# A change to a kernel

A Trainium2 kernel in raw Bass. Each change is traced through the code before it is run; then its result is given, and at the end why.

## The inputs

From the reference program:

~~~python
D_MODEL = 1024
BATCH = 1
SEQ = 256
DEPTH = 2
CHUNK = 64
N_MEM = 256
N_BRANCH = 5
BRANCH_WIDTH = D_MODEL // 2
N_HEADS = 4
HEAD_DIM = BRANCH_WIDTH // N_HEADS
SB_BLOCK = 128
GMLP_BLOCK = 128
GM_GROUPS = 4
CONV_WIDTH = 4
ROPE_BASE = 10000.0
EPS = 1e-6
_first_inputs = first_inputs
_narrow_inputs = first_inputs
XA_HEADS = 4
XA_HD = D_MODEL // XA_HEADS
W_A = D_MODEL
H_A = 8
HD_A = W_A // H_A
CONV_A = 4
C_RG = 8.0
W_B = D_MODEL // 2
POOL_WINDOWS = (2, 4, 8, 16)
G_B = len(POOL_WINDOWS)
HD_B = W_B // G_B
IN_AB = 2 * W_A + W_B
OUT_AB = W_A + W_B
CONV_C = 31
D_FF = 3 * D_MODEL
CONV_F = 3
N_EVEN = (DEPTH + 1) // 2
N_ODD = DEPTH // 2
_drawn_inputs = setup_inputs
def setup_inputs(seed=0):
    out = dict(first_inputs(seed))
    for name, value in second_inputs(seed + 1).items():
        if name != "x":
            out[name + "_2"] = value
    return out
def setup_inputs(seed=0):
    import zlib
    import numpy as np
    out = dict(_drawn_inputs(seed))
    spreads = {}
    factors = {'ab_norm_2': 6.898,
     'a_conv_b_2': 4.79,
     'a_gate_x_b_2': 8.0,
     'a_gate_a_b_2': 8.0,
     'b_group_b_2': 8.0,
     'c_norm_2': 25.709,
     'c_b_pw1_2': 47.451,
     'c_dw_b_2': 36.162,
     'c_ln_g_2': 33.012,
     'c_ln_b_2': 64.0,
     'c_b_pw2_2': 52.904,
     'xa_norm_2': 8.0,
     'xa_mem_norm_2': 8.0,
     'f_norm_2': 4.029,
     'f_dw_b_2': 8.0,
     'final_norm_2': 7.738}
    for name, (base, spread) in spreads.items():
        noise = np.random.default_rng([zlib.crc32(name.encode()), seed]).standard_normal(out[name].shape)
        drawn = base * np.exp(spread * noise) if base else spread * noise
        out[name] = jnp.asarray(drawn.astype(out[name].dtype))
    for name, factor in factors.items():
        out[name] = (out[name] * factor).astype(out[name].dtype)
    return out
~~~

## The kernel

This version passes the check below. Parts that the changes do not touch are left out, as marked.

~~~python
import concourse.bass as bass
import numpy as np
from concourse import mybir
from contextlib import ExitStack
F32 = mybir.dt.float32
F32R = mybir.dt.float32r
I32 = mybir.dt.int32
ACT = mybir.ActivationFunctionType
ALU = mybir.AluOpType
AX = mybir.AxisListType
P = 128
S, D = 256, 1024
NT, KD = S // P, D // P
DEPTH = 2
W = D // 2
H, HD = 4, P
# ... lines 17 to 40 left out
    for at, inner, valid, other in ((C_LKM, -1.0, 0.0, -1.0), (C_NB, 0.0, -BIG, 0.0)):
# ... lines 42 to 48 left out
        at = C_DEC + 2 * P * h
# ... lines 50 to 54 left out
def windows():
    t = np.arange(1, S + 1)
    return np.tile(np.concatenate([1.0 / np.minimum(t, 2 ** (g + 1)) for g in range(4)]).astype(np.float32), (P, 1))
# ... lines 58 to 75 left out
    def at(self, name, stage=None):
        return self.known[stage or self.stage, name] if self.known else 1
# ... lines 78 to 83 left out
def build(nc, A, out, known):
    kn = known or [None] * 4
    now = [None]
    PC, SC, VC, GC = (Count(kn[i], now) for i in range(4))
    ctx = ExitStack()
    with ctx:
# ... lines 90 to 96 left out
        memT = sb("mem_features", [P, KD, S])
# ... lines 98 to 109 left out
        cols = sb("vector_columns", [P, 104])
# ... lines 111 to 123 left out
        mem_rstd = [st[:, 11, t:t + 1] for t in range(NT)]
        ps = [ctx.enter_context(nc.psum_tensor(f"bank{i}", [P, 512], F32)) for i in range(BANKS)]
        pe_done, act_done, vec_done, pool_done = (sem(n) for n in ("pe_done", "act_done", "vec_done", "pool_done"))
        raw_full = [sem(f"raw{i}_full") for i in range(RAW)]
        hi_done, lo_done = sem("hi_done"), sem("lo_done")
        ident_in, const_in, x0_in, x1_in, mem_in = (sem(n) for n in ("ident_in", "const_in", "x0_in", "x1_in", "mem_in"))
        cols_in, pos_in, bif_in, cols2_in, mem2_in = (sem(n) for n in ("cols_in", "pos_in", "bif_in", "cols2_in", "mem2_in"))
        brow_in, win_in, ws_in, out_done = (sem(n) for n in ("brow_in", "win_in", "ws_in", "out_done"))
        memT_in = [sem(f"memT{i}_in") for i in range(3)]
        mem2T_in, first_in, first_hi = (sem(n) for n in ("mem2T_in", "first_in", "first_hi"))
        def sec(i, n=1):
            return arena[:, i:i + n, :].rearrange("p a n -> p (a n)")
        def tok(i):
            return arena[:, i, :].rearrange("p (t n) -> p t n", t=NT)
        def tok4(i):
            return arena[:, i, :].rearrange("p (t h n) -> p t h n", t=NT, h=H)
        def feat(i, n=1):
            return sec(i, n).rearrange("p (j s) -> p j s", s=S)
        def featr(i, n=1):
            return arr[:, i:i + n, :].rearrange("p a (j s) -> p (a j) s", s=S)
        def rows_of(i, n=2):
            return sec(i, n).rearrange("p (t n) -> p t n", t=NT)
        def con(at, n=P):
# ... lines 147 to 152 left out
        junk = wsT[:, :, :].rearrange("p g q -> p (g q)")
# ... lines 154 to 157 left out
        M_HL = {"L0": parts_of(17), "L1": parts_of(13), "X": parts_of(4)}
        Y_HL = [(featr(18), featr(23)), (featr(0), featr(1))]
        YB_HL = (featr(13), featr(14))
        F_HL = [(featr(8), featr(10)), (featr(9), featr(11))]
        MEM_PIECES = ((0, 2), (2, 4), (4, 8))
# ... lines 163 to 180 left out
        for l in range(DEPTH):
            ORDER[f"L{l}"] = (four("mk") + (two("mv") if l == 0 else []) + four("hT") + two("sbq") + four("sbk") + pick("mlif", 0)
                              + two("sbv") + pick("mrs", 0) + two("sbz") + (two("mv") if l else []) + four("sbs") + two("mlq", "mlk") + four("sbw") + two("mlv")
# ... lines 184 to 199 left out
        for stage in ("L0", "L1", "AB", "X0", "F0", "C", "X1", "F1"):
# ... lines 201 to 216 left out
                PLACE[stage, name, i] = b
                last[b] = (stage, name, i)
                touched[b] = len(PLACE)
        def pieces(prev):
# ... lines 221 to 227 stand in the diff
        def halves(b):
            return b[:, :].rearrange("p (j s) -> p j s", j=2)
        def quarters(b):
            return b[:, :].rearrange("p (h n) -> p h n", h=4)
        def weight_order():
            got = []
            def kmaj(name, lead):
                ap = A[name]
# ... lines 236 to 238 left out
            def col(name, lead, c, us=(0, 1, 2, 3)):
                ap = kmaj(name, lead)
                got.extend((True, ap[:, 2 * u:2 * u + 2, c:c + W]) for u in us)
            def quarter(name, lead, c):
                ap = kmaj(name, lead)
                got.extend((True, ap[:, 4 * u:4 * u + 4, c:c + S]) for u in range(2))
# ... lines 245 to 251 left out
            def plain(ap):
                got.append((False, ap))
# ... lines 254 to 259 left out
            for l in range(DEPTH):
# ... lines 261 to 263 left out
                else:
                    ap = kmaj("w_mem_kv", (l,))
                    got.extend((True, ap[:, 4 * u:4 * u + 4, i * S:(i + 1) * S]) for u in range(2) for i in range(2))
# ... lines 267 to 269 left out
                got.append((True, kmaj("w_in", (l,))[:, :, MLI:MLI + 2 * H]))
# ... lines 271 to 278 left out
            def heads(name):
                return A[name][0].rearrange("h i j -> i h j")
# ... lines 281 to 316 left out
            return got
        UNITS = weight_order()
        SPLITS = [n for n, (s, _) in enumerate(UNITS) if s]
        NTH = {n: q for q, n in enumerate(SPLITS)}
# ... lines 321 to 323 left out
        def spread(slot, n):
            return slot.rearrange("p (k n c m) -> p k n c m", k=KD, n=2, c=2)[:, :, n, :, 0:H]
        def gate_columns(n):
            return raw[:, n % RAW, 0:KD * 2 * H].rearrange("p (k c m) -> p k c m", k=KD, c=2)
        def splitter(C, emit):
            def up_to(n):
                while C.split < min(n, len(SPLITS)):
                    emit(C.split, SPLITS[C.split])
                    C.split += 1
            def for_tile(name, i, stage=None):
# ... lines 334 to 336 left out
                up_to(n)
            def past(name, i, more, stage=None):
                if known:
                    up_to(PC.split_at((name, i), stage) + more)
            return up_to, for_tile, past
# ... lines 342 to 361 stand in the diff
                    sp.dma_start(cst[:, 0:P], A["constants"][:, 0:P]).then_inc(ident_in, 16)
                if n == RAW:
                    sp.dma_start(cst[:, P:C_ALL], A["constants"][:, P:C_ALL]).then_inc(const_in, 16)
                if n >= RAW:
                    sp.wait_ge(pe_done, PC.at(n - RAW, "unit"))
                k, m = src.shape[1], src.shape[2]
                dst = raw[:, r, 0:k * m].rearrange("p (k m) -> p k m", k=k)
                if m < 64:
                    with nc.allow_non_contiguous_dma(reason="eight gate columns"):
                        sp.dma_start(dst, src).then_inc(raw_full[r], 16)
                else:
                    sp.dma_start(dst, src).then_inc(raw_full[r], 16)
            sp.wait_ge(vec_done, VC.at("final0", "end"))
            sp.dma_start(out[0][0:P, :], rows_of(0)[:, 0, :]).then_inc(out_done, 16)
            sp.wait_ge(act_done, SC.at("half", "end"))
            sp.dma_start(out[0][P:S, 0:W], rows_of(0)[:, 1, 0:W]).then_inc(out_done, 16)
            sp.wait_ge(vec_done, VC.at("final1", "end"))
            sp.dma_start(out[0][P:S, W:D], rows_of(0)[:, 1, W:D]).then_inc(out_done, 16)
            sp.wait_ge(out_done, 48)
        @block.gpsimd
# ... lines 382 to 387 stand in the diff
            for n, name in enumerate(("b_igate", "b_fgate")):
                for l in range(DEPTH):
                    with nc.allow_non_contiguous_dma(reason="one bias per partition"):
                        pool.dma_start(bif[32 * n:32 * n + H, l:l + 1], A[name][l].rearrange("(h a) -> h a", a=1)).then_inc(bif_in, 16)
            def layer_rows(l):
                for name, o, n in (("norm_post", 0, D), ("gm_ln_g", D, W), ("gm_ln_b", D + W, W)):
                    pool.dma_start(brow[:, o:o + n], A[name][l].rearrange("(a n) -> a n", a=1).to_broadcast([P, n]))\
                        .then_inc(brow_in, 16)
            for l in range(DEPTH):
                GC.enter(f"L{l}")
                if l:
                    pool.wait_ge(pe_done, PC.at(("up4", 3), "L0"))
# ... lines 400 to 406 stand in the diff
                nc.gpsimd.memset(stab.bitcast(F32), 0.0).then_inc(pool_done, GC("stab0"))
                if l == 0:
                    pool.dma_start(cols2[:, :], A["columns_2"]).then_inc(cols2_in, 16)
# ... lines 410 to 415 stand in the diff
            pool.dma_start(sec(17), A["windows"]).then_inc(win_in, 16)
            pool.wait_ge(vec_done, VC.at("res", "L1"))
            pool.dma_start(brow[:, 0:D], A["c_b_pw2_2"].to_broadcast([P, D])).then_inc(brow_in, 16)
            def diagonals(ft, ds):
                for d in ds:
# ... lines 421 to 423 left out
            pool.dma_start(brow[:, D:2 * D], A["final_norm_2"].rearrange("(a d) -> a d", a=1).to_broadcast([P, D]))\
# ... lines 425 to 431 left out
            for n, (ft, d) in enumerate(TAPS):
# ... lines 433 to 446 left out
        def _(act):
            def link(ins, *names):
                ins.then_inc(act_done, SC(*names))
                act.wait_ge(act_done, SC.n)
            def emit(q, n):
                if n == 0:
                    act.wait_ge(first_in, 16)
                    nc.scalar.activation(w_hi[:, 0, 0:W], raw[:, 0, 0:W], ACT.Copy).then_inc(first_hi, 1)
                    act.wait_ge(raw_full[0], 16)
                    nc.scalar.activation(w_hi[:, 0, W:2 * W], raw[:, 0, W:2 * W], ACT.Copy).then_inc(hi_done, 1)
# ... lines 457 to 461 left out
                if w < W:
                    nc.scalar.activation(spread(w_hi[:, q % SPLIT, :], 0), gate_columns(n), ACT.Copy).then_inc(hi_done, 1)
                    return
                nc.scalar.activation(w_hi[:, q % SPLIT, 0:w], raw[:, n % RAW, 0:w], ACT.Copy).then_inc(hi_done, 1)
            up_to, for_tile, past = splitter(SC, emit)
            def filled(name, i=0, more=None):
                if more is None:
                    for_tile(name, i)
                else:
                    past(name, i, more)
                act.wait_ge(pe_done, PC.at((name, i)))
                return bank(SC, name, i)
# ... lines 474 to 476 left out
            def copy(dst, name, i, func=ACT.Copy, *marks, view=None, **kw):
                b = filled(name, i)
                link(nc.scalar.activation(dst, (view(b) if view else b[:, :]), func, **kw), ("free", name, i), *marks)
            def claim(name, i):
                stage, *tile = BEFORE[SC.stage, name, i]
                key = ("free", *tile)
# ... lines 483 to 485 left out
            def part(dst, name, i, *marks):
                link(nc.scalar.activation(dst, halves(filled(name, i)), ACT.Copy), *marks)
            def log_exp_table():
                act.preload_act_table_set("natural_log_exp_and_others")
            def square(src, name, t, n):
                link(nc.scalar.activation(junk, src, ACT.Square, accum_out=st[:, 8, 2 * t + n:2 * t + n + 1]), f"{name}.ss{n}{t}")
            def root(name, t, stage=None):
                act.wait_ge(vec_done, after_vec(f"{'next' if stage else name}.base{t}", stage))
                link(nc.scalar.activation(st[:, 1, t:t + 1], st[:, 8, 2 * t + 1:2 * t + 2], ACT.Ln, scale=1.0 / D,
                                          bias=st[:, 9, t:t + 1]))
                link(nc.scalar.activation(st[:, 1, t:t + 1], st[:, 1, t:t + 1], ACT.Exp, scale=-0.5), f"{name}.rstd{t}")
# ... lines 497 to 504 left out
            def mem_norm(src):
                for t in range(NT):
                    for n in range(2):
                        square(src[:, t, n * 512:(n + 1) * 512], "mem", t, n)
                for t in range(NT):
                    act.wait_ge(vec_done, after_vec(f"mem.base{t}"))
                    link(nc.scalar.activation(mem_rstd[t], st[:, 8, 2 * t + 1:2 * t + 2], ACT.Ln, scale=1.0 / D, bias=st[:, 9, t:t + 1]))
                    link(nc.scalar.activation(mem_rstd[t], mem_rstd[t], ACT.Exp, scale=-0.5), f"mem.rstd{t}")
# ... lines 513 to 521 left out
            def gains(col, c):
                for i in range(4):
                    b = halves(filled("hT", i, ahead(SC, i)))
                    for j in range(2):
                        k = 2 * i + j
                        link(nc.scalar.activation(h_hi[:, k, :], b[:, j, :], ACT.Copy, scale=c[:, col + k:col + k + 1]),
                             f"h_hi{k}")
            def mem_gains(dst, col, c, of):
                act.wait_ge(vec_done, after_vec("memn", of))
                for k in range(KD):
                    link(nc.scalar.activation(dst[0][:, k, :], memT[:, k, :], ACT.Copy, scale=c[:, col + k:col + k + 1]),
                         f"n_hi{k}")
            def rms(name, n):
                act.wait_ge(vec_done, after_vec(name + ".ms"))
                link(nc.scalar.activation(st[:, 1, 0:n], st[:, 0, 0:n], ACT.Ln))
                link(nc.scalar.activation(st[:, 1, 0:n], st[:, 1, 0:n], ACT.Exp, scale=-0.5), name + ".rstd")
            def layer(l):
                SC.enter(f"L{l}")
# ... lines 540 to 557 stand in the diff
                if l:
                    for_tile("mk", 3)
                for i in range(2):
                    copy(feat(0)[:, 2 * i:2 * i + 2, :], "sbq", i, ACT.Copy, f"sbq{i}", view=halves, scale=HD ** -0.5)
                for_tile("sbk", 3)
                log_exp_table()
                act.wait_ge(vec_done, after_vec("mlf"))
# ... lines 565 to 579 stand in the diff
                    for t in range(NT):
                        copy(tok(5)[:, t, :], "mv", t, ACT.Copy, f"mv{t}")
                sbr = sec(13, 2)
                log_exp_table()
                if l:
                    act.wait_ge(cols2_in, 16)
                    link(nc.scalar.activation(lam[:, 0, :], cols2[:, COL_AB + 64:COL_AB + 72], ACT.Abs))
                    link(nc.scalar.activation(lam[:, 0, :], lam[:, 0, :], ACT.Exp, scale=-1.0))
                    link(nc.scalar.activation(lam[:, 0, :], lam[:, 0, :], ACT.Ln, bias=1.0), "lam.ln")
                for h in range(H):
# ... lines 590 to 592 left out
                    link(nc.scalar.activation(e, e, ACT.Exp, scale=-1.0))
                    link(nc.scalar.activation(e, e, ACT.Ln, bias=1.0), f"sbln{h}")
                def taps(n, name, s):
                    for i in range(2):
                        b = halves(filled(name, i))
                        for j in range(2):
                            ft = 2 * i + j
                            c = 52 * l + 16 + 16 * n + 12 + ft
                            link(nc.scalar.activation(feat(s)[:, ft, :], b[:, j, :], ACT.Copy, scale=cols[:, c:c + 1]),
# ... lines 602 to 608 left out
                for t in range(NT):
                    copy(values_one(t)[:, :, 0:HD], "mlv", t, ACT.Copy, view=quarters)
                    link(nc.scalar.activation(values_one(t)[:, :, HD:HD + 1], ones[:, 0:H].unsqueeze(2), ACT.Copy), f"mlv{t}")
                b = filled("mle")
                link(nc.scalar.activation(st[:, 2, :], b[:, 0:8], ACT.Exp))
                link(nc.scalar.activation(st[:, 3, :], b[:, 8:16], ACT.Copy), ("free", "mle", 0), "mlem")
                mlr = sec(15, 2)
                for h in range(H):
# ... lines 617 to 619 left out
                    link(nc.scalar.activation(mlr[:, o + S:o + TRI], b[:, S:TRI], ACT.Exp, bias=st[:, 3, H + h:H + h + 1]),
                         ("free", "mld", h), f"mld{h}")
# ... lines 622 to 624 left out
                for t in range(NT):
                    copy(tok(9)[:, t, :], "mlo", t, ACT.Sigmoid)
                for t in range(NT):
                    copy(tok(10)[:, t, :], "mlz", t, ACT.Silu, *(["mlz"] if t else []))
                for name, s in (("rtq", 0), ("rtk", 1)):
                    for t in range(NT):
                        copy(tok(s)[:, t, :], name, t, ACT.Copy, f"{name}{t}")
                for i in range(4):
                    b = summed(filled("mly", i))
                    link(nc.scalar.activation(st[:, 3, 2 * i:2 * i + 2].unsqueeze(2), b[:, :, HD:HD + 1], ACT.Abs), f"mln.abs{i}")
# ... lines 635 to 661 left out
                for h in range(H):
                    act.wait_ge(vec_done, after_vec(f"xamax{h}"))
                    b = filled("xas", h)
                    for t in range(NT):
                        link(nc.scalar.activation(pr[:, h * 512 + t * S:h * 512 + (t + 1) * S], b[:, t * S:(t + 1) * S], ACT.Exp,
                                                  scale=HD ** -0.5, bias=st[:, 4, 2 * h + t:2 * h + t + 1],
# ... lines 668 to 710 left out
            for i in range(4):
                b = halves(filled("rec", i))
                for j in range(2):
                    ft = 2 * i + j
                    link(nc.scalar.activation(feat(2, 2)[:, ft, :], b[:, j, :], ACT.Identity,
                                              scale=cols2[:, COL_AB + 8 + 24 + ft:COL_AB + 8 + 25 + ft],
# ... lines 717 to 744 left out
            def cross(l):
# ... lines 746 to 751 left out
                def soft(h):
                    act.wait_ge(vec_done, after_vec(f"max{h}"))
                    b = filled("s", h)
                    for t in range(NT):
                        link(nc.scalar.activation(pr[:, h * 512 + t * S:h * 512 + (t + 1) * S], b[:, t * S:(t + 1) * S], ACT.Exp,
                                                  scale=1.0 / 16, bias=st[:, 4, 2 * h + t:2 * h + t + 1],
# ... lines 758 to 854 left out
            for u in range(4):
                act.wait_ge(vec_done, after_vec(f"xhat{u}"))
                for ft in (2 * u, 2 * u + 1):
                    link(nc.scalar.activation(feat(10, 2)[:, ft, :], feat(8, 2)[:, ft, :], ACT.Silu,
                                              scale=cols2[:, COL_C + 32 + ft:COL_C + 33 + ft], bias=cols2[:, COL_C + 40 + ft:COL_C + 41 + ft]),
# ... lines 860 to 870 left out
        def _(dve):
            def link(ins, *names):
                ins.then_inc(vec_done, VC(*names))
                dve.wait_ge(vec_done, VC.n)
            tt, ts, stt = nc.vector.tensor_tensor, nc.vector.tensor_scalar, nc.vector.scalar_tensor_tensor
# ... lines 876 to 886 left out
            up_to, for_tile, past = splitter(VC, emit)
            def filled(name, i=0, more=None):
                if more is None:
                    for_tile(name, i)
                else:
                    past(name, i, more)
                dve.wait_ge(pe_done, PC.at((name, i)))
                return bank(VC, name, i)
            act_mark = SC.at
            def after_act(name, stage=None):
                up_to(SC.split_at(name, stage))
                return SC.at(name, stage)
            def base(name, t, stage=None):
                dve.wait_ge(act_done, after_act(f"{name}.ss0{t}", stage))
                link(ts(st[:, 9, t:t + 1], st[:, 8, 2 * t:2 * t + 1], 1.0 / D, EPS, ALU.mult, ALU.add), f"{'next' if stage else name}.base{t}")
# ... lines 902 to 915 left out
            def low_part(col, c):
                for i in range(4):
                    b = halves(filled("hT", i, ahead(VC, i)))
                    for j in range(2):
                        k = 2 * i + j
                        dve.wait_ge(act_done, after_act(f"h_hi{k | 1}"))
                        link(stt(h_lo[:, k, :], b[:, j, :], c[:, col + k:col + k + 1], h_hi[:, k, :].bitcast(F32),
                                 ALU.mult, ALU.subtract), *([("free", "hT", i), "h_lo%d" % i] if j else []))
            def both(dst, name, f, more=None):
                b = filled(name, f, more)[:, :].rearrange("p (n s) -> p s n", n=2)
                link(nc.vector.tensor_reduce(dst, b, AX.X, ALU.add), ("free", name, f), f"{name}sum{f}")
# ... lines 927 to 929 left out
            def mem_low(dst, col, c):
                for k in range(KD):
                    dve.wait_ge(act_done, after_act(f"n_hi{k}"))
                    link(stt(dst[1][:, k, :], memT[:, k, :], c[:, col + k:col + k + 1], dst[0][:, k, :].bitcast(F32),
                             ALU.mult, ALU.subtract), *([f"n_lo{k // 2}"] if k % 2 else []))
            def low_of_bank(name, i, hi, lo, waits, *marks):
                b = halves(filled(name, i, 4 if name == "mgT" and i < 2 else None))
                dve.wait_ge(act_done, act_mark(waits) if name == "mgT" and i < 2 else after_act(waits))
                link(tt(lo, b, hi.bitcast(F32), ALU.subtract), ("free", name, i), *marks)
            xn = rows_of(22)
            cosv, sinv = (trig[:, a].unsqueeze(2).to_broadcast([P, NT, H, 64]) for a in range(2))
            def angles():
# ... lines 942 to 946 left out
                for t in range(NT):
                    link(ts(ang[:, t, :], con(C_INV, 64), pos_f[:, t:t + 1], None, ALU.mult))
                MAGIC = 1.5 * 2.0 ** 23
                link(ts(n, ang, float(1 / (2 * np.pi)), MAGIC, ALU.mult, ALU.add))
                link(ts(n, n, MAGIC, None, ALU.subtract))
                c1_ = 6.28125
                c2_ = float(np.float32(np.round((2 * np.pi - c1_) * 2 ** 20) / 2 ** 20))
                c3_ = float(2 * np.pi - c1_ - c2_)
# ... lines 955 to 959 left out
                link(ts(cs[:, 1], r, PI, -PI, ALU.min, ALU.max))
                past("mlif", 0, 6)
                link(ts(r, r, float(np.pi / 2), None, ALU.add))
                link(ts(n, r, float(np.pi), float(-2 * np.pi), ALU.is_gt, ALU.mult))
                link(tt(r, r, n, ALU.add))
                link(ts(cs[:, 0], r, PI, -PI, ALU.min, ALU.max), "trig.in")
            def residual(then):
                for n, t in pieces("X"):
                    if n and not t:
                        for i in range(NT):
                            base("h", i, then)
                        if then == "end":
                            link(tt(rows_of(0)[:, 1, 0:W], xs[:, 1, 0:W], brow[:, D:D + W], ALU.mult), "gained")
                    b = filled("o", 2 * n + t, 2 if n else None)
                    xv = xs[:, t, n * 512:(n + 1) * 512]
                    link(tt(xv, b[:, :], xv, ALU.add), ("free", "o", 2 * n + t), f"res{n}{t}")
            def layer(l):
                VC.enter(f"L{l}")
                if l == 0:
                    link(nc.vector.memset(sec(16)[:, 0:S], 0.0), "warm")
                    hi, lo = M_HL["L0"][:2]
                    dve.wait_ge(cols_in, 16)
# ... lines 982 to 1000 stand in the diff
                    all_of(feat(4), "mk", (2, 3), 2)
                all_of(feat(1), "sbk", range(4), 4)
                b = filled("mlif")
                dve.wait_ge(bif_in, 4 * 16)
                link(ts(gr[:, 0, :], b[32:32 + H, 0:S], bif[32:32 + H, l:l + 1], None, ALU.add))
                link(tt(gr[:, 0, :], b[96:96 + H, 0:S], gr[:, 0, :], ALU.add), "mlf")
                link(ts(gr[:, 2, :], b[0:H, 0:S], bif[0:H, l:l + 1], None, ALU.add))
                link(tt(gr[:, 2, :], b[64:64 + H, 0:S], gr[:, 2, :], ALU.add), ("free", "mlif", 0))
                dve.wait_ge(act_done, after_act("mlf.ln"))
                link(stt(gr[:, 0, :], gr[:, 0, :], 0.0, gr[:, 1, :], ALU.min, ALU.subtract))
                link(ts(gr[:, 1, :], gr[:, 0, :], 0.0, 1.0, ALU.mult, ALU.add))
# ... lines 1012 to 1014 left out
                link(ts(gr[:, 0, :], gr[:, 1, :], -1.0, None, ALU.mult))
                link(tt(gr[:, 3, :], gr[:, 0, :], gr[:, 3, :], ALU.subtract), "mlrows")
                dve.wait_ge(pool_done, GC.at("stab0"))
                link(nc.vector.tensor_copy(stab[0:H, :], gr[:, 0, :]))
                if l == 0:
                    dve.wait_ge(const_in, 16)
                    link(nc.vector.tensor_copy(ident_r[:, :], ident))
# ... lines 1022 to 1030 stand in the diff
                    dve.wait_ge(cols2_in, 16)
                    lc = cols2[:, COL_AB + 64:COL_AB + 72]
                    link(ts(lam[:, 1, :], lc, -1.0, 0.0, ALU.mult, ALU.max))
                    dve.wait_ge(act_done, after_act("lam.ln"))
# ... lines 1035 to 1046 stand in the diff
                    b = bank(VC, "sbs", h)
                    dve.wait_ge(act_done, after_act(f"sbln{h}"))
                    link(stt(e, b[:, 0:TRI], 0.0, e, ALU.max, ALU.add))
                    link(tt(e, e, con(C_LKM, TRI), ALU.mult), f"sblk{h}")
                def conv(n, name, s):
                    for i in range(2):
                        b = halves(filled(name, i))
                        for j in range(2):
                            ft = 2 * i + j
                            dve.wait_ge(act_done, after_act(f"{name}.tap{ft | 1}"))
                            for d in range(1, 4):
                                c = 52 * l + 16 + 16 * n + 4 * (3 - d) + ft
                                y = feat(s)[:, ft, d:S]
                                marks = [("free", name, i)] if d == 3 and j == 1 else []
                                if marks and i == 1:
                                    marks.append(name + ".conv")
                                link(stt(y, b[:, j, 0:S - d], cols[:, c:c + 1], y, ALU.mult, ALU.add), *marks)
                conv(0, "mlq", 11)
                conv(1, "mlk", 12)
                for h in range(H):
# ... lines 1067 to 1072 stand in the diff
                    link(tt(tok(3)[:, t, :], b[:, :], tok(3)[:, t, :], ALU.mult), ("free", "sby", t), f"y0{t}")
                mlr = sec(15, 2)
                for h in range(H):
                    e = mlr[:, h * TRI:(h + 1) * TRI]
                    b = filled("mls", h)
                    dve.wait_ge(act_done, after_act(f"mld{h}"))
                    link(stt(e, b[:, 0:TRI], HD ** -0.5, e, ALU.mult, ALU.mult), f"mlsc{h}", ("free", "mls", h))
# ... lines 1080 to 1091 left out
                dve.wait_ge(act_done, after_act("trig", "L0"))
# ... lines 1093 to 1097 left out
                def head_norm(name, gate):
                    hb = sec(22).rearrange("p (g n) -> p g n", g=8)
                    link(nc.vector.tensor_reduce(st[:, 6, :], hb, AX.X, ALU.add))
                    link(ts(st[:, 6, :], st[:, 6, :], 1.0 / HD, None, ALU.mult))
                    link(tt(hb, hb, st[:, 6, :].unsqueeze(2).to_broadcast([P, 8, HD]), ALU.subtract), name + ".cen")
                    dve.wait_ge(act_done, after_act(name + ".sq"))
                    link(nc.vector.tensor_reduce(st[:, 6, :], sec(9).rearrange("p (g n) -> p g n", g=8), AX.X, ALU.add))
                    link(ts(st[:, 0, :], st[:, 6, :], 1.0 / HD, EPS, ALU.mult, ALU.add), name + ".ms")
                    dve.wait_ge(act_done, after_act(name + ".rstd"))
                    link(tt(hb, hb, st[:, 1, :].unsqueeze(2).to_broadcast([P, 8, HD]), ALU.mult))
                    link(tt(sec(gate), sec(gate), sec(22), ALU.mult), name + ".y")
                for i in range(4):
                    b = summed(filled("mly", i))[:, :, 0:HD]
                    t, h = i // 2, i % 2 * 2
                    link(tt(tok4(22)[:, t, h:h + 2], b, st[:, 2, 2 * i:2 * i + 2].unsqueeze(2).to_broadcast([P, 2, HD]), ALU.mult),
                         ("free", "mly", i))
                dve.wait_ge(pool_done, GC.at("mloz"))
                head_norm("ml", 10)
                for t in range(NT):
                    dve.wait_ge(act_done, after_act(f"gmv{t}"))
                    link(nc.vector.bn_stats(bst[:, 0:6], tok(20)[:, t, :]))
                    link(nc.vector.bn_aggr(st[:, 7, 2 * t:2 * t + 2], bst[:, 0:6]))
                for t in range(NT):
                    link(ts(st[:, 0, t:t + 1], st[:, 7, 2 * t + 1:2 * t + 2], EPS, None, ALU.add), *(["gm.ms"] if t else []))
                for h in range(H):
# ... lines 1123 to 1126 left out
                    link(tt(e[:, S:TRI], b[:, S:TRI], dec[:, 0:P], ALU.mult), f"rtsc{h}", ("free", "rts", h))
                dve.wait_ge(act_done, after_act("gm.rstd"))
                for t in range(NT):
                    link(ts(tok(20)[:, t, :], tok(20)[:, t, :], st[:, 7, 2 * t:2 * t + 1], st[:, 1, t:t + 1], ALU.subtract, ALU.mult))
# ... lines 1131 to 1138 left out
                    link(nc.vector.tensor_copy(tok(22)[:, t, :], b[:, :]), ("free", "rty", t))
# ... lines 1140 to 1157 left out
                def y_low(b):
                    hi, lo = Y_HL[b % 2]
# ... lines 1160 to 1164 left out
                def merge(b, tiles=(0, 1, 2, 3)):
                    g = rows_of(8 if b % 2 == 0 else 19)
                    for i in tiles:
# ... lines 1168 to 1170 left out
                        gv, mv = g[:, t, n * 512:(n + 1) * 512], mg[:, t, n * 512:(n + 1) * 512]
# ... lines 1172 to 1276 left out
            for n in range(2):
                dve.wait_ge(act_done, after_act(f"ya{n}hi"))
# ... lines 1279 to 1308 left out
            def ffn(l):
# ... lines 1310 to 1317 left out
                for j in range(6):
# ... lines 1319 to 1336 left out
                    dve.wait_ge(act_done, after_act(f"h{j}hi"))
# ... lines 1338 to 1367 left out
                    link(nc.vector.tensor_copy(y[:, ft, 0:30], acc[:, j, 0:30]), f"dw{ft}", *([("free", "y", i)] if j else []))
# ... lines 1369 to 1410 left out
        def _(pe):
# ... lines 1412 to 1418 left out
                    key = ("free", *tile)
# ... lines 1420 to 1461 left out
            def proj_T(name, i0=0, src=H_HL, us=ALL, first=True, last=True, hi=None, lo=None):
# ... lines 1463 to 1467 left out
                for u in us:
                    w = unit(2, W, high=bool(lo))
                    ends = last and u == us[-1]
                    if lo:
                        for n in range(2):
                            for kk in range(2):
                                if n == 0:
                                    pe.wait_ge(hi[0], hi[1](2 * u + kk))
# ... lines 1476 to 1488 left out
            def proj_F(name, i0=0, src=H_HL, us=ALL, first=True, last=True, hi=None, lo=None):
# ... lines 1490 to 1495 left out
                for u in us:
                    w = unit(2, W, high=bool(lo))
                    ends = last and u == us[-1]
                    if lo:
                        for n in range(2):
                            for kk in range(2):
                                if n == 0:
                                    pe.wait_ge(hi[0], hi[1](2 * u + kk))
# ... lines 1504 to 1602 left out
            def layer(l):
# ... lines 1604 to 1612 left out
                else:
                    pe.wait_ge(vec_done, VC.at("n_lo3", "L0"))
# ... lines 1615 to 1628 left out
                pe.wait_ge(act_done, SC.at("mem.rstd1"))
# ... lines 1630 to 1888 left out
            def proj_Q(name, q, staged=False):
# ... lines 1890 to 1894 left out
                for u in range(2):
# ... lines 1896 to 1905 left out
                    for j in range(2):
                        for kk in range(4):
                            if staged and j == 0 and kk % 2 == 0:
                                pe.wait_ge(vec_done, features_lo(2 * u + kk // 2))
                            for n, (wp, sp_) in enumerate(passes(w, H_HL)):
# ... lines 1911 to 1942 left out
            proj_T("v", 0, src=M_HL["X"], us=(0, 1), last=False)
            b = begin("var", 0)
            for k in range(KD):
                pe.wait_ge(act_done, SC.at(f"sq{k // 2}"))
                ins = mm(b[:, 0:S], ones, feat(10, 2)[:, k, :], start=k == 0, stop=k == KD - 1)
            end(ins, "var", 0)
            proj_T("v", 0, src=M_HL["X"], us=(2, 3), first=False)
            for n in range(2):
                proj_T("o", 2 * n, **({} if n else dict(hi=(vec_done, lambda k: VC.at(f"c_hi{k // 2}")), lo=lambda u: VC.at(f"c_lo{u}"))))
# ... lines 1952 to 1955 left out
COL_AB, COL_C, COL_F = 0, 80, (376, 496)
_INS = ["x", "mem", "positions", "norm_post", "w_in", "b_igate", "b_fgate", "gm_ln_g",
        "gm_ln_b", "w_mem_kv", "w_up", "w_out", "mem_2", "ab_w_in_2",
        "a_gate_x_w_2", "a_gate_a_w_2", "b_group_w_2", "ab_w_out_2", "c_w_pw1_2",
        "c_w_pw2_2", "c_b_pw2_2", "xa_wq_2", "xa_wk_2", "xa_wv_2", "xa_wo_2", "f_w_up_2", "f_w_down_2", "final_norm_2"]
# ... lines 1961 to 1966 stand in the diff
                         I["a_lambda_2"][0], I["b_group_b_2"][0], I["b_scale_2"][0],
                         I["c_norm_2"][0], I["c_b_pw1_2"][0], I["c_dw_b_2"][0], I["c_ln_g_2"][0], I["c_ln_b_2"][0],
                         I["c_dw_w_2"][0]]
# ... lines 1970 to 1976 stand in the diff
def kernel(**inputs):
    import numpy as _np
    import concourse.bacc as _bacc
    from concourse import mybir as _mybir
    from concourse.bass_utils import run_bass_kernel_spmd as _run
    arrays = {f"in_{n}_dram": _np.ascontiguousarray(inputs[n]) for n in _INS}
    arrays.update((f"in_{n}_dram", v) for n, v in laid_out(_np, inputs).items())
    known, before = None, ()
    while known != before:
        before = known
        nc = _bacc.Bacc("TRN2", target_bir_lowering=False, num_devices=1, dynamic_dma_scratch_size=4096)
        A = {n: nc.dram_tensor(f"in_{n}_dram", arrays[f"in_{n}_dram"].shape,
# ... lines 1989 to 1991 left out
        known = build(nc, A, out, known)
    r = _run(nc, [arrays], core_ids=[0])
    return r.results[0]["out_0_dram"]
~~~

## The check

Each version is built for the chip and then run in the instruction-level simulator with its race detector on. The run must end, and the outputs must be finite and agree with the reference within bounds. A version can fail by a data race, a semaphore race, a deadlock, NaN or inf, wrong values, a read of memory that it has not written, or a refusal by the build. The simulator fills memory that was never written with NaN and refuses most reads of bytes that still belong to an earlier tile. The race detector takes semaphore waits and drains, with what follows from them, as order. Queue order serves between TensorE's matmuls and transposes, except in the row-tile case below; on another engine it does not order a compute instruction's write after an earlier compute instruction's read, whatever the distance. It also counts as data races, when nothing orders them, two engines on one PSUM bank and 32-partition quadrant, reads included; two matmuls from different row tiles of one tiling mode into one bank and quadrant; and two Pool instructions in which different Q7 cores both read or both write the same 16 partitions, the cores being counted from each operand's start partition. A wait on an engine's compute instruction covers its earlier compute instructions. Most reads of SBUF or PSUM bytes last written under another tensor's name are refused, padding included.

## Change 1, to the kernel above

~~~diff
--- before.py
+++ after.py
@@ -221,7 +221,7 @@
             return [(n, t) for t in range(NT) for n in range(2)] if prev[0] == "L" else [(n, t) for n in range(2) for t in range(NT)]
         def ahead(C, i):
             if C.stage == "L0":
-                return (1, 1, 2, 3)[i]
+                return (2, 2, 3, 3)[i]
             return 2 + {"L1": 1, "AB": 1, "X0": 1, "X1": 1, "F0": 2, "C": 2}.get(C.stage, 0)
         def bank(C, name, i=0):
             return ps[PLACE[C.stage, name, i]]
@@ -342,20 +342,21 @@
         block = ctx.enter_context(nc.Block())
         @block.sync
         def _(sp):
-            mT = A["memT"].rearrange("(k p) s -> p k s", p=P)
-            for i, (k0, k1) in enumerate(MEM_PIECES[:2]):
-                sp.dma_start(memT[:, k0:k1, :], mT[:, k0:k1, :]).then_inc(memT_in[i], 16)
+            def mem_piece(i):
+                k0, k1 = MEM_PIECES[i]
+                sp.dma_start(memT[:, k0:k1, :], A["memT"][:, k0:k1, :]).then_inc(memT_in[i], 16)
+            mem_piece(0)
             for n, (split, src) in enumerate(UNITS):
                 r = n % RAW
                 if n == 0:
                     dst = raw[:, 0, 0:W].rearrange("p (k m) -> p k m", k=2)
                     sp.dma_start(dst, src[:, 0:2, :]).then_inc(first_in, 16)
+                    mem_piece(1)
                     dst = raw[:, 0, W:2 * W].rearrange("p (k m) -> p k m", k=2)
                     sp.dma_start(dst, src[:, 2:4, :]).then_inc(raw_full[0], 16)
                     continue
-                if n == 2:
-                    k0, k1 = MEM_PIECES[2]
-                    sp.dma_start(memT[:, k0:k1, :], mT[:, k0:k1, :]).then_inc(memT_in[2], 16)
+                if n == 1:
+                    mem_piece(2)
                 if n == 4:
                     for t, s in enumerate((x0_in, x1_in)):
                         sp.dma_start(xs[:, t, :], A["x"][0][t * P:(t + 1) * P, :]).then_inc(s, 16)
@@ -382,6 +383,7 @@
         def _(pool):
             GC.enter("L0")
             nc.gpsimd.memset(epsc, EPS).then_inc(pool_done, GC("eps"))
+            pool.wait_ge(x1_in, 16)
             pool.dma_start(arena[:, 6:8, :], A["mem"][0].rearrange("(t p) d -> p t d", p=P)).then_inc(mem_in, 16)
             with nc.allow_non_contiguous_dma(reason="one position per partition"):
                 pool.dma_start(pos_i[:, :], A["positions"][0].rearrange("(t p) -> p t", p=P)).then_inc(pos_in, 16)
@@ -400,7 +402,7 @@
                     pool.dma_start(arena[:, 17:19, :], A["mem_2"][0].rearrange("(t p) d -> p t d", p=P)).then_inc(mem2_in, 16)
                     pool.wait_ge(act_done, SC.at("n_hi7", "L0"))
                     pool.wait_ge(vec_done, VC.at("n_lo3", "L0"))
-                    pool.dma_start(memT[:, :, :], A["mem_2T"].rearrange("(k p) s -> p k s", p=P)).then_inc(mem2T_in, 16)
+                    pool.dma_start(memT[:, :, :], A["mem_2T"]).then_inc(mem2T_in, 16)
                     pool.wait_ge(vec_done, VC.at("res", "L0"))
                     layer_rows(1)
                 pool.wait_ge(pe_done, PC.at(("hT", 3)))
@@ -410,6 +412,7 @@
                     pool.wait_ge(pe_done, PC.at(("sbv", 1)))
                     layer_rows(0)
                 pool.wait_ge(act_done, SC.at("mlz"))
+                pool.wait_ge(vec_done, VC.at("memn"))
                 pool.dma_start(wsT[:, :, :], A["gm_wsT"][l]).then_inc(ws_in, 16)
                 nc.gpsimd.tensor_tensor(sec(10), sec(10), sec(9), ALU.mult).then_inc(pool_done, GC("mloz"))
             pool.wait_ge(pe_done, PC.at(("up4", 3), "L1"))
@@ -540,18 +543,27 @@
                 if l == 0:
                     act.dma_start(cols[:, :], A["columns"]).then_inc(cols_in, 16)
                     log_exp_table()
-                    up_to(4)
+                    hi = M_HL["L0"][0]
+                    act.wait_ge(cols_in, 16)
+                    for i, (k0, k1) in enumerate(MEM_PIECES):
+                        up_to(i + 1)
+                        if i == 0:
+                            continue
+                        act.wait_ge(memT_in[i], 16)
+                        for k in range(k0, k1):
+                            link(nc.scalar.activation(hi[:, k, :], memT[:, k, :], ACT.Copy, scale=cols[:, 8 + k:9 + k]), f"m_hi{k}")
+                    up_to(5)
                     act.wait_ge(pool_done, GC.at("eps"))
                     for t, s in enumerate((x0_in, x1_in)):
-                        up_to(4 + 2 * t)
+                        up_to(6 + t)
                         act.wait_ge(s, 16)
                         link(nc.scalar.activation(sec(21), xs[:, t, :], ACT.Square, accum_out=st[:, 8, t:t + 1]))
                         link(nc.scalar.activation(st[:, 1, t:t + 1], st[:, 8, t:t + 1], ACT.Ln, scale=1.0 / D, bias=epsc))
                         link(nc.scalar.activation(st[:, 1, t:t + 1], st[:, 1, t:t + 1], ACT.Exp, scale=-0.5), f"h.rstd{t}")
-                    act.wait_ge(mem_in, 16)
-                    mem_norm(rows_of(6))
+                    up_to(10)
                     for t in range(NT):
-                        copy(tok(5)[:, t, :], "mv", t, ACT.Copy, f"mv{t}", scale=mem_rstd[t])
+                        b = filled("mv", t, 2)
+                        link(nc.scalar.activation(tok(5)[:, t, :], b[:, :], ACT.Copy), ("free", "mv", t), f"mv{t}")
                 else:
                     next_norm("L0")
                 gains(52 * l, cols)
@@ -565,15 +577,19 @@
                 link(nc.scalar.activation(gr[:, 1, :], gr[:, 0, :], ACT.Abs))
                 link(nc.scalar.activation(gr[:, 1, :], gr[:, 1, :], ACT.Exp, scale=-1.0))
                 link(nc.scalar.activation(gr[:, 1, :], gr[:, 1, :], ACT.Ln, bias=1.0), "mlf.ln")
-                if l:
-                    act.wait_ge(mem2_in, 16)
-                    mem_norm(rows_of(17))
+                act.wait_ge(mem2_in if l else mem_in, 16)
+                mem_norm(rows_of(17 if l else 6))
+                if l == 0:
+                    for t in range(NT):
+                        link(nc.scalar.activation(tok(5)[:, t, :], tok(5)[:, t, :], ACT.Copy, scale=mem_rstd[t]), f"mvs{t}")
                 for t in range(NT):
                     copy(tok(2)[:, t, :], "sbv", t, ACT.Copy, f"sbv{t}")
                 if l == 0:
                     act.wait_ge(vec_done, after_vec("trig.in"))
                     link(nc.scalar.activation(trig[:, :, :, :], arena[:, 15, 0:256].rearrange("p (a t n) -> p a t n", a=2, t=2),
                                               ACT.Sin), "trig")
+                b = filled("mrs")
+                link(nc.scalar.activation(junk[:, 0:S], b[:, 0:S], ACT.Copy), ("free", "mrs", 0), "mrs")
                 for t in range(NT):
                     copy(tok(3)[:, t, :], "sbz", t, ACT.Silu, f"sbz{t}")
                 if l:
@@ -982,19 +998,17 @@
                     for i, (k0, k1) in enumerate(MEM_PIECES):
                         dve.wait_ge(memT_in[i], 16)
                         for k in range(k0, k1):
-                            link(ts(hi[:, k, :], memT[:, k, :], cols[:, 8 + k:9 + k], None, ALU.mult))
-                        for k in range(k0, k1):
+                            if i:
+                                dve.wait_ge(act_done, SC.at(f"m_hi{k}"))
+                            else:
+                                link(ts(hi[:, k, :], memT[:, k, :], cols[:, 8 + k:9 + k], None, ALU.mult))
                             link(stt(lo[:, k, :], memT[:, k, :], cols[:, 8 + k:9 + k], hi[:, k, :].bitcast(F32),
                                      ALU.mult, ALU.subtract), f"m_lo{k}")
-                        if i == 1:
-                            up_to(2)
-                    up_to(4)
+                        up_to(i + 1)
+                    up_to(5)
                     all_of(feat(4), "mk", range(4), 2)
                 whole_norm(xs, xn, "h", "xn", based=True)
-                if l == 0:
-                    for t in range(NT):
-                        base("mem", t)
-                else:
+                if l:
                     all_of(feat(4), "mk", (0, 1), 2)
                 low_part(52 * l, cols)
                 if l:
@@ -1022,9 +1036,8 @@
                     link(nc.vector.tensor_copy(mask_r, con(C_MLN)))
                     link(tt(pair_r[:, 0:H], ident[:, 0:H], ident[:, 32:32 + H], ALU.add))
                 link(tt(stab[32:32 + H, :], gr[:, 0, :], stab[0:H, :].bitcast(F32), ALU.subtract), "mlstab")
-                if l:
-                    for t in range(NT):
-                        base("mem", t)
+                for t in range(NT):
+                    base("mem", t)
                 if l == 0:
                     angles()
                 else:
@@ -1035,12 +1048,6 @@
                     link(tt(lam[:, 1, :], lam[:, 1, :], lam[:, 0, :], ALU.add))
                     link(ts(lam[:, 2, :], lam[:, 1, :], -8.0, None, ALU.mult))
                     link(ts(lam[:, 3, :], lam[:, 1, :], 8.0, None, ALU.mult), "lam")
-                b = filled("mrs")[:, 0:S].unsqueeze(1)
-                if l == 0:
-                    link(tt(feat(4), feat(4), b.to_broadcast([P, 4, S]), ALU.mult), "mk")
-                else:
-                    dve.wait_ge(mem2T_in, 16)
-                link(tt(memT[:, :, :], memT[:, :, :], b.to_broadcast([P, KD, S]), ALU.mult), "memn", ("free", "mrs", 0))
                 sbr = sec(13, 2)
                 for h in range(H):
                     e = sbr[:, h * TRI:(h + 1) * TRI]
@@ -1067,6 +1074,13 @@
                     e = sbr[:, h * TRI:(h + 1) * TRI]
                     b = filled("sbw", h)
                     link(stt(e, b[:, 0:TRI], 0.0, con(C_NB, TRI), ALU.min, ALU.add), f"sblog{h}", ("free", "sbw", h))
+                dve.wait_ge(act_done, after_act("mrs"))
+                b = junk[:, 0:S].unsqueeze(1)
+                if l == 0:
+                    link(tt(feat(4), feat(4), b.to_broadcast([P, 4, S]), ALU.mult), "mk")
+                else:
+                    dve.wait_ge(mem2T_in, 16)
+                link(tt(memT[:, :, :], memT[:, :, :], b.to_broadcast([P, KD, S]), ALU.mult), "memn")
                 for t in range(NT):
                     b = filled("sby", t)
                     dve.wait_ge(act_done, after_act(f"sbz{t}"))
@@ -1961,6 +1975,8 @@
 _LAID = ["memT", "mem_2T", "columns", "columns_2", "gm_wsT", "constants", "windows"]
 def columns(np, rows):
     return np.concatenate([np.reshape(r, (-1, P)) for r in rows]).T
+def feature_major(np, m):
+    return np.reshape(m.T, (KD, P, S)).transpose(1, 0, 2)
 def laid_out(np, inputs):
     I = inputs
     first, second = [], [I["ab_norm_2"][0], I["a_conv_w_2"][0], I["a_conv_b_2"][0], I["a_gate_x_b_2"][0], I["a_gate_a_b_2"][0],
@@ -1970,7 +1986,7 @@
     for l in range(DEPTH):
         first += [I["norm_pre"][l], I["mem_norm"][l], I["conv_q"][l], I["conv_k"][l], I["gm_bs"][l]]
         second += [I["xa_norm_2"][l], I["xa_mem_norm_2"][l], I["f_norm_2"][l], I["f_dw_w_2"][l], I["f_dw_b_2"][l]]
-    got = {"memT": I["mem"][0].T, "mem_2T": I["mem_2"][0].T, "columns": columns(np, first),
+    got = {"memT": feature_major(np, I["mem"][0]), "mem_2T": feature_major(np, I["mem_2"][0]), "columns": columns(np, first),
            "columns_2": columns(np, second), "gm_wsT": np.transpose(I["gm_ws"], (0, 3, 1, 2)),
            "constants": constants(), "windows": windows()}
     return {n: np.ascontiguousarray(got[n]) for n in _LAID}
~~~

### Trace

1. Hunks, in order.
 - `ahead` in L0 becomes (2,2,3,3).
 - SP sends memT in three pieces around unit 0, with piece 2 before unit 1, from a `[P, KD, S]` source.
 - Pool waits for `x1_in` before the `mem` load into arena 6:8.
 - `mem_2T` is loaded without a rearrange.
 - Pool waits for `memn` before loading `wsT`.
 - ScalarE makes `hi[:, 2..7]` (`m_hi`), copies `mv` unscaled and freezes the split counts at 1, 2, 3, 5, 6, 7, 10.
 - ScalarE runs `mem_norm` after `mlf.ln` in both layers, then scales `tok(5)` (`mvs`), then copies `mrs` from PSUM into `junk[:, 0:S]`.
 - VectorE makes only hi 0 and 1, with `up_to(i + 1)` and `up_to(5)`.
 - The mem bases move after `mlstab`.
 - The `mrs` products move after `sblog` and read `junk`.
 - The host adds `feature_major`.

2. Host layout. `m.T` is (1024, 256). Reshaped to (8,128,256) and transposed, it is (128,8,256) with element [p,k,s] = m.T[128k+p, s]. The old `"(k p) s -> p k s"` gave the same. The DRAM shape comes from `arrays[...]`.shape, so `A["memT"][:, k0:k1, :]` and the whole `A["mem_2T"]` both match `memT[P, KD, S]`.

3. SP order: piece 0, first half of unit 0, piece 1, second half, piece 2, unit 1. Each piece has its own `memT_in[i]`, incremented once by 16. ScalarE and VectorE both wait for 16, the full value. No two loads share a semaphore here.

4. ScalarE start. `cols_in` is waited for before the first read of `cols`. i=0: `up_to(1)`, continue. i=1: `up_to(2)`, memT_in[1], k = 2, 3. i=2: `up_to(3)`, memT_in[2], k = 4..7. VectorE: k = 0, 1 make hi and lo itself, behind `cols_in`; k = 2..7 wait `SC.at(f"m_hi{k}")` and then read hi and memT. Nothing VectorE does at this point is needed by `m_hi`, apart from weight slots, which start empty for the first three splits unless SPLIT is under three.

5. Does TensorE still have order behind the ScalarE-written hi? Its waits in lines 1604 to 1612 are left out. VectorE's hi instructions carried no name before, and `m_lo{k}` did. An `m_lo{k}` wait covers `m_hi{k}`, because VectorE waited for that mark before the `m_lo`. No other named mark for it appears.

6. Could the larger split counts deadlock? Suppose mk uses splits 0..3 and mv 4..7. ScalarE does 5, 6, x0, h.rstd0, 7, x1, h.rstd1, then 10. VectorE does 5, copies mk, which brings it to 6, then `whole_norm` waits for the rstd marks; reaching them through `after_act` brings it to 7. After xn, `low_part` calls `filled("hT", 0, 2)`, whose `up_to` runs before its wait on TensorE, giving 10 again. ScalarE's split 9 needs unit 9−SPLIT finished. With SPLIT 3 that is unit 6, whose low half VectorE emits without needing ScalarE beyond h.rstd1. With SPLIT 2 it is unit 7, emitted in `low_part`, after xn. h.rstd1 precedes `up_to(10)`, so there is no cycle. `filled("mv", t, 2)` asks for 8+2 = 10, agreeing with the literal.

7. Pool's `x1_in` wait: SP sends x at n == 4, before any slot wait, and the mem load is not needed by units 0..3. `stab0` comes later on Pool and needs `hT` tile 3, which does not depend on `mem_in`. No cycle.

8. `mem_norm` in L0. ScalarE: `mlf.ln`, wait `mem_in`, squares, then wait `mem.base0`. VectorE: `mlf.ln` wait, `stab0`, `mlstab`, then `base("mem")` waiting `mem.ss00` and `mem.ss01`. The squares do not need base, so both advance. TensorE's `mem.rstd1` wait serves both layers; L1 already made that mark after its own `mlif`, so TensorE must wait after `mlif`, and the mark can be reached. Arena 6:8 is now read later; the printed writers in between use sections 0 to 5, 13 to 23. The scratch of `angles` (lines 942 to 946) is left out, with only section 15 shown.

9. Low halves for sbv and sbz. In L0 ScalarE copies sbv before `trig` and `mrs`; VectorE reaches `past("mlif", 0, 6)` inside `angles`, covering sbv's weights, before `trig.in`. Then sbz: the old `filled("mrs")` on VectorE is gone, but `after_act("sbln0")` first calls `up_to(SC.split_at("sbln0"))`, which includes whatever ScalarE split for sbz. In L1 `after_act("lam.ln")` does it. The circular wait is avoided in both.

10. `junk` lifetime. `junk` is a view of `wsT`, the same tensor name, 512 columns, so 256 fit. Writers: the mem squares, then the `mrs` copy on ScalarE, in linked order. VectorE reads it after `after_act("mrs")`. The next printed writer in the layer is Pool's `wsT` load, which waits `mlz` (ScalarE past the copy) and now `memn` (VectorE past its reads). The next layer's squares follow the residual. In L1 the previous `wsT` readers were already ordered before the squares.

11. If `wsT` were F32R the copy would round; its declaration is left out. VectorE's F32R reads are bitcast, and `junk` is read plain, which points to F32.

12. `mrs` bank: its only printed reader is now ScalarE, which marks `("free", "mrs", 0)`, so the bank is freed by its last reader. Other tiles, `mv` for one, are freed by ScalarE marks too.

13. `memn` moved after `sblog`. ScalarE's `mem_gains` waits for it. `M_HL["L1"]` occupies 13..16, which hold `sbr` and `mlr`, so it must come after both. Between `mrs` and `sblog`, VectorE needs only sbln, taps and sbw, none of which printed lines tie to `memn`. The `mk` product is likewise used only at the later cross attention.

14. `tok(5)`: copied as `mv{t}`, then scaled in place. If TensorE waits for only `mv1`, is the scaled value ordered? Its values follow the `xas` softmax, whose exps are later on ScalarE than `mvs`; a wait on these covers `mvs`. Scaling after the product is the same arithmetic, since the factor is per token row.

15. memT: VectorE's `memn` overwrites it after waiting for every `m_hi`. L1's reload waits `n_hi7` and `n_lo3`; the L1 product waits `mem2T_in`. Statistics in `st` 8 and 9 follow L1's existing pattern.

16. No fault is established. The riskiest new access is `mrs` parked in `junk`; `pool.wait_ge(vec_done, VC.at("memn"))` closes it. The residue is in hidden lines: the scratch of `angles` against arena 6:8, and TensorE's memory waits. The forecast is that it passes.

Verdict before the run: it passes the check (chance of passing: 77 in 100).

### Result

The version passed the check.

## Why change 1 passed

A near version deadlocked:

~~~text
DeadlockException: Deadlock detected!
simulate(): machine quiescent with 29 timeline(s) still parked — deadlock:
  core 0 I-1203: parked on SemWait { wait: SyncWait { sync_type: semaphore, id: 100, ant_name: Some("pe_done"), wait_mode: sem_ge_imm, wait_value: Some(32), wait_reg: None }, receive_overhead_ns: 8 }
  core 0 I-1558: parked on SemWait { wait: SyncWait { sync_type: semaphore, id: 104, ant_name: Some("raw0_full"), wait_mode: sem_ge_imm, wait_value: Some(48), wait_reg: None }, receive_overhead_ns: 4 }
[cut]
~~~

From that version to this one:

~~~diff
--- before.py
+++ after.py
@@ -1009,8 +1009,5 @@
                     all_of(feat(4), "mk", range(4), 2)
                 whole_norm(xs, xn, "h", "xn", based=True)
-                if l == 0:
-                    for t in range(NT):
-                        base("mem", t)
-                else:
+                if l:
                     all_of(feat(4), "mk", (0, 1), 2)
                 low_part(52 * l, cols)
@@ -1040,7 +1037,6 @@
                     link(tt(pair_r[:, 0:H], ident[:, 0:H], ident[:, 32:32 + H], ALU.add))
                 link(tt(stab[32:32 + H, :], gr[:, 0, :], stab[0:H, :].bitcast(F32), ALU.subtract), "mlstab")
-                if l:
-                    for t in range(NT):
-                        base("mem", t)
+                for t in range(NT):
+                    base("mem", t)
                 if l == 0:
                     angles()
~~~

The place most easily broken is the position of `base("mem", t)` on VectorE in L0. `base` waits for ScalarE's `mem.ss0{t}`, and ScalarE now runs `mem_norm` only after `mlf.ln`. That mark follows `act.wait_ge(vec_done, after_vec("mlf"))`, and VectorE makes `mlf` after `low_part`. Here both bases stand after `mlstab`, where VectorE has already made `mlf` and waited for `mlf.ln`, so the squares can run.

The near version called the bases before `low_part`, while ScalarE's squares came after its `mlf` wait. VectorE's queue could then reach neither `low_part` nor `mlf`, and the wait closed on itself. Also, `after_act` runs `up_to(SC.split_at(name, stage))` before `base` waits. At that place it demands weight splits that ScalarE reaches only later.

The message fits: one parked wait is `raw0_full` at 48, the third fill of slot 0. Another is `pe_done` at 32. VectorE is likely parked in that early split, with TensorE starved of `h_lo` and SP of free slots. The message names no engine or pair. The deciding rule comes from the code: each engine's waits run in program order, so a mark must not be awaited ahead of the work that its producer needs.

The trace in hindsight. The forecast was right. Step 8 decided it: it followed ScalarE from `mlf.ln` to the squares and VectorE from `mlstab` to `base`, the order that the near version lacked. It did not say that the older position before `low_part` would close a cycle.

Step 6 supposed the numbering of the splits and the value of SPLIT. Steps 5, 11, 13 and 14 rested partly on left-out TensorE waits, the dtype of `wsT`, the extent of `parts_of(13)` and the place where `mk` and `mv` are used. Step 8 left the scratch of `angles` open, and step 9 guessed which weights `past("mlif", 0, 6)` covers.

The pass settles these doubts for the simulator. The chip was not run.

To carry over. When a block moves later on one engine, see that each other engine's wait for one of its marks stands behind everything that this mark now needs from that other engine. Count the weight splits that a helper such as `after_act` emits before it waits.
